# Two-layer trunk: gated, dilated and memory attention, product-key experts, layer norms

A Trainium2 kernel in Tile, and a series of changes to it. Each change is traced through the code, then its result is given.

The kernel carries 256 tokens, as two row tiles of 128, through two mixing layers and two product-key expert layers, each closed by a layer norm. Weights stream as blocks: `load` fills one of three `raw` tiles, `split` makes high and low parts in four `sh` and four `sl` slots, and `mm3` or `row_blocks` multiplies them on TensorE into PSUM. The expert layer computes all hidden units in four chunks `s["gh", c]`, multiplies them by gates built from one-hot matmuls, and accumulates the V product in `acc`. Gates of chunks 2 and 3 go through the DRAM tile `self.gates` and return in `back` tiles that reuse the `xTh` and `xTl` slots. `merge` and `weave` fix the order in which the code emits this work, and Tile adds the semaphores and slot waits.

## The inputs

The reference program's inputs, by name, type and shape:

~~~text
x: float32 [1, 256, 1024]
mem: float32 [1, 256, 1024]
a_w_in: float32 [1, 1024, 2576]
a_w_gate2: float32 [1, 16, 384]
a_b_gate: float32 [1, 384]
a_norm_g: float32 [1, 768]
b_w_in: float32 [1, 1024, 2560]
shared_w_kv: float32 [1024, 1536]
w_mem_kv: float32 [2, 1024, 512]
w_out: float32 [2, 1024, 1024]
ln_mix_g: float32 [2, 1024]
ln_mix_b: float32 [2, 1024]
ln_ffn_g: float32 [2, 1024]
ln_ffn_b: float32 [2, 1024]
peer_w_q: float32 [2, 1024, 2048]
peer_sub_keys: float32 [2, 2, 128, 128]
peer_u: float32 [2, 16384, 1024]
peer_v: float32 [2, 16384, 1024]
~~~

## The kernel

This version passes the check below. Parts that the changes do not touch are left out, as marked.

~~~python
import math
from contextlib import ExitStack
import concourse.bass as bass
import concourse.tile as tile
from concourse import mybir
from concourse.masks import make_identity
from concourse._compat import with_exitstack
F32 = mybir.dt.float32
F32R = mybir.dt.float32r
F16 = mybir.dt.float16
I32 = mybir.dt.int32
U32 = mybir.dt.uint32
AF = mybir.ActivationFunctionType
ALU = mybir.AluOpType
AX = mybir.AxisListType
PSUM = bass.MemoryType.PSUM
P = 128
D = 1024
T = 256
NT = 2
NC = 8
ALPHA = 4.0 ** 0.25
LN_EPS = 1e-5
HEAD_EPS = 1e-6
G_HEADS, G_DK, G_DV, G_RANK, G_CHUNK = 4, 96, 192, 16, 64
A_Q, A_K, A_V, A_R, A_G, A_M = 0, 384, 768, 1536, 2304, 2320
SLOTS = 6
HEADS, TOPK, KEYS = 8, 16, 128
CAND = 16 + 15 * 8
CH = 32
RAW, SPL = 3, 4
LOAD, SPLIT = 2, 3
LATE = 3
MS, GA, DE = 1, 1, 4
BETW = 2
WARM = (16, 5)
RT = 4
ABUF = 3
GSC = 2048.0
GS = 8
HEAD = 3
SLICE = 64
GHW = (1.14, 0.6, 0.6, 0.6)
class Trunk:
    def __init__(self, ctx, tc, args, out):
        self.ctx, self.tc, self.nc = ctx, tc, tc.nc
        self.a, self.out = args, out
        self.ev = []
        self.nw2 = self.nsplit = 0
        self.owed = []
        self.cons = ctx.enter_context(tc.tile_pool(name="cons", bufs=1))
        self.st = ctx.enter_context(tc.tile_pool(name="st", bufs=2))
        self.dr = ctx.enter_context(tc.tile_pool(name="dr", bufs=1, space=bass.MemoryType.DRAM))
    def do(self, f, *a):
        self.ev.append(("do", f, a, False, 0.0))
    def fill(self, weight, f, *a):
        self.ev.append(("do", f, a, True, weight))
    def free(self, k):
        self.ev.append(("free", k))
    def block(self, kind, src, use, part=0):
        self.ev.append(("blk", kind, src, use, part))
    def take(self):
        e, self.ev = self.ev, []
        return e
    @staticmethod
    def merge(main, side):
        whole = sum(e[4] for e in side)
        res, k, got = [], 0, 0.0
        for i, e in enumerate(main):
            res.append(e)
            while k < len(side) and got + side[k][4] / 2 <= (i + 1) * whole / len(main):
                got += side[k][4]
                res.append(side[k])
                k += 1
        return res + side[k:]
    @staticmethod
    def weave(main, plan):
        res, n = [], -1
        for e in main:
            res.append(e)
            if e[0] == "blk":
                n += 1
                for at, steps in plan:
                    if at == n:
                        res += steps
        return res
    def step(self, f, *a):
        return [("do", f, a, False, 0.0)]
    def drive(self, ev):
# ... lines 90 to 97 left out
        def load(upto):
            nonlocal loaded
            while loaded < min(len(loads), upto):
                raw[loaded] = self.load(loads[loaded][1], loads[loaded][2])
                loaded += 1
# ... lines 103 to 108 left out
        def splits(upto):
            nonlocal split
            while split < min(len(blocks), upto, caps[0] if caps else upto):
                load(unit[split] + 1)
                self.settle()
                done[split] = self.split(*blocks[split][1:3], raw[unit[split]], blocks[split][4])
                split += 1
# ... lines 116 to 145 left out
    def settle(self):
        for f in self.owed:
            f()
        self.owed = []
    def load(self, kind, src):
        nc = self.nc
        r = self.st.tile([P, 2 * D], F32, name="raw", tag="raw", bufs=RAW)
# ... lines 153 to 172 left out
    def split(self, kind, src, r, part):
# ... lines 174 to 185 left out
        def lo(*a):
            if kind[1:] == "d":
                self.owed.append(lambda: nc.vector.tensor_tensor(*a))
            else:
                (nc.vector if vector else nc.gpsimd).tensor_tensor(*a)
        if kind[0] == "u":
            l = self.st.tile([P, 8, 4, 32], F32R, name="ul", tag="sl", bufs=SPL)
            h = self.st.tile([P, 8, 4, 32], F32R, name="uh", tag="sh", bufs=SPL)
            t = self.st.tile([P, 8, 4, 32], F32, name="ut", tag="ut", bufs=2)
# ... lines 195 to 198 left out
        h = self.st.tile([P, D], F32R, name="vh", tag="sh", bufs=SPL)
        l = self.st.tile([P, D], F32R, name="vl", tag="sl", bufs=SPL)
# ... lines 201 to 205 left out
    def mm3(self, out, sh, sl, mh, ml, start, stop, skip=False):
        mm = self.nc.tensor.matmul
        mm(out, lhsT=sh, rhs=mh, start=start, stop=False, skip_group_check=skip)
        mm(out, lhsT=sh, rhs=ml, start=False, stop=False, skip_group_check=skip)
        mm(out, lhsT=sl, rhs=mh, start=False, stop=stop, skip_group_check=skip)
    def w(self, shape=None, name="w"):
        return self.pa.tile(shape or [P, 512], F32, name=name, tag="w", bufs=3 if self.wide else 4)
    def w2(self, shape=None, name="w2"):
        if "acc" in self.s:
            return self.w(shape, name)
        self.nw2 = (self.nw2 + 1) % 4
        if self.wide:
            return self.pa.tile(shape or [P, 512], F32, name=name, tag="acc%d" % (self.nw2 % 2), bufs=1)
        return self.pa.tile(shape or [P, 512], F32, name=name, tag="acc%d%d" % divmod(self.nw2, 2), bufs=1)
    def proj_t(self, x, src, kind="vc", evac=None, part=0, late=False):
        def use(wh, wl):
            xh, xl = x()
            ps = self.w(name="pt")[:wh.shape[2], :T]
            for c in range(NC):
                self.mm3(ps, wh[:, c], wl[:, c], xh[:, c], xl[:, c], c == 0, c == NC - 1)
            return lambda: evac(ps) if late else (evac(ps), None)[1]
        self.block(kind, src, use, part)
    def proj_n(self, x, src, evac):
        hold = {}
        def use(part, wh, wl):
            xh, xl = x()
            wh = wh.rearrange("p (c n) -> p c n", n=256)
            wl = wl.rearrange("p (c n) -> p c n", n=256)
            for t in range(NT):
                if part == 0:
                    hold[t] = self.w(name="pn")
                for c in range(4):
                    k = 4 * part + c
                    self.mm3(hold[t][:, :256], xh[:, k, P * t:P * t + P], xl[:, k, P * t:P * t + P],
                             wh[:, c], wl[:, c], k == 0, k == NC - 1)
            if part:
                return lambda: ([evac(t, hold[t][:, :256]) for t in range(NT)], None)[1]
        for part in range(2):
            self.block("vn", src, lambda h, l, part=part: use(part, h, l), part)
    def consts(self):
        nc, c = self.nc, self.cons
        self.ident = c.tile([P, P], F32, name="ident")
        make_identity(nc, self.ident)
        self.ident16 = c.tile([P, P], F16, name="ident16")
        nc.vector.tensor_copy(self.ident16, self.ident)
        self.eps_ln = c.tile([P, 1], F32, name="eps_ln")
        nc.vector.memset(self.eps_ln, LN_EPS)
        self.eps_hd = c.tile([P, 1], F32, name="eps_hd")
        nc.vector.memset(self.eps_hd, HEAD_EPS)
        self.keysT = c.tile([P, 2, P], F32, name="keysT")
        self.kmT = c.tile([P, 2, T], F32, name="kmT")
        self.vm = c.tile([P, NT, 256], F32, name="vm")
        self.away = self.dr.tile([P, CH, T], F32, name="away")
        self.gates = self.dr.tile([T // GS, P, 2, CH * GS], F32, name="later")
        self.spill = [self.dr.tile([T, D], F32, name=f"spill{i}") for i in range(3)]
    def root(self, s, v, scale, eps):
        n = v.shape[1]
        self.nc.scalar.activation(s[:, n:2 * n], v, AF.Sqrt, bias=eps, scale=scale)
    def newton(self, out, s, v, scale, eps):
        nc, n = self.nc, v.shape[1]
        ve, t, y = (s[:, n * k:n * k + n] for k in range(3))
# ... lines 267 to 278 left out
    def pair(self, pool, tag):
        return (pool.tile([P, NC, T], F32R, name=tag + "h", tag=tag + "h", bufs=1),
                pool.tile([P, NC, T], F32R, name=tag + "l", tag=tag + "l", bufs=1))
    def transposed(self, dst, src, t):
        nc = self.nc
        h, l = dst
# ... lines 285 to 291 left out
    def ln_load(self, g, b, n, tag):
# ... lines 293 to 296 left out
        else:
            r = s["ln"] = (s.pop("rows") if "rows" in s else
                           self.pl.tile([P, 7, D], F32, name="rows", tag=tag, bufs=3 if tag == "big" else 1))
# ... lines 300 to 304 left out
    def ln_parts(self, n, t):
        v = D if n == 1 else 256 * (2 if t == 0 else 3)
        return slice(0, v), slice(v, D)
    def ln_sums(self, n, t):
# ... lines 309 to 311 left out
        mv = s["mv", t] = self.cons.tile([P, 8], F32, name="mv", tag="mv", bufs=2)
# ... lines 313 to 322 left out
    def ln_side(self, n, t):
        nc, r, nm = self.nc, self.s["ln"], self.s["mv", t][:, 2:3]
        x, y, w = r[:, 2 + t], r[:, 4 + t], self.ln_parts(n, t)[1]
        nc.scalar.activation(y[:, w], x[:, w], AF.Identity, bias=nm)
        nc.gpsimd.tensor_tensor(y[:, w], y[:, w], r[:, 0, w], ALU.mult)
    def ln_root(self, n, t):
        nc, mv = self.nc, self.s["mv", t]
        rs = mv[:, 4:5]
        self.newton(rs, mv[:, 5:8], mv[:, 3:4], 1.0 / D, LN_EPS)
        y, w = self.s["ln"][:, 4 + t], self.ln_parts(n, t)[1]
        if n != 1:
            nc.scalar.activation(y[:, w], y[:, w], AF.Copy, scale=rs)
    def ln_norm(self, n, t):
        nc, s = self.nc, self.s
        r, mv = s["ln"], s.pop(("mv", t))
        x, y, b, rs = r[:, 2 + t], r[:, 4 + t], r[:, 1], mv[:, 4:5]
        v, w = self.ln_parts(n, t)
        if n % 2:
            if n != 1:
                nc.gpsimd.tensor_tensor(x[:, w], y[:, w], b[:, w], ALU.add)
            for p in [slice(0, 512), slice(512, v.stop)] if n == 3 and t else [v]:
                nc.vector.scalar_tensor_tensor(x[:, p], y[:, p], rs, b[:, p], op0=ALU.mult, op1=ALU.add)
            return
        x = x.rearrange("p (c i q) -> p i c q", c=8, q=32)
        for k in range(4):
            yk, bk = (a[:, 256 * k:256 * k + 256].rearrange("p (c q) -> p c q", q=32) for a in (y, b))
            if 256 * k < v.stop:
                nc.vector.scalar_tensor_tensor(x[:, k], yk, rs, bk, op0=ALU.mult, op1=ALU.add)
            else:
                nc.gpsimd.tensor_tensor(x[:, k], yk, bk, ALU.add)
    def warm(self, n):
        ps, h = self.w(name="warm"), self.s["catT"][0]
        for k in range(n):
            self.nc.tensor.matmul(ps, lhsT=h[:, 0, :P], rhs=h[:, 0:2], start=True, stop=True)
    def ln_turn(self, n, t):
        r = self.s["ln"]
        if t == 0:
            self.xT = self.pair(self.cons, "xT")
        self.transposed(self.xT, r[:, 2 + t], t)
    def ln_out(self, n, t):
        nc, r = self.nc, self.s["ln"]
        y = r[:, 2 + t]
        if n % 2 == 0:
            y = r[:, 4 + t]
            nc.scalar.activation(y.rearrange("p (i c q) -> p c i q", c=8, q=32),
                                 r[:, 2 + t].rearrange("p (c i q) -> p c i q", c=8, q=32), AF.Copy)
        for w in ([slice(0, 512), slice(512, D)] if n == 3 and t else [slice(0, D)]):
            (nc.sync if n == 3 else nc.scalar).dma_start(out=(self.out[0] if n == 3 else self.spill[n])[P * t:P * t + P, w], in_=y[:, w])
    def finish(self, n, between=None):
        self.do(self.ln_sums, n, 0)
        if n != 1:
            self.do(self.ln_side, n, 0)
        self.do(self.ln_root, n, 0)
        if n == 3:
            self.do(self.ln_norm, n, 0)
            self.do(self.ln_out, n, 0)
        self.do(lambda: [f() for f in self.s.pop("late")])
        if n % 2 == 0:
            self.do(self.warm, WARM[0])
        self.do(self.ln_sums, n, 1)
        if n != 3:
            self.do(self.ln_norm, n, 0)
        if n != 1:
            self.do(self.ln_side, n, 1)
        self.do(self.ln_root, n, 1)
        self.do(self.ln_norm, n, 1)
        self.do(self.s.pop, "acc")
        if n < 3:
            turns = [("do", self.ln_turn, (n, t), False, 0.0) for t in range(NT)]
            if between:
                head = self.take()
                between()
                self.ev = head + self.weave(self.take(), [(BETW, turns)])
            else:
                self.ev += turns[:1]
                self.do(self.warm, WARM[1])
                self.free(1)
                self.ev += turns[1:]
                self.free(2)
            self.do(self.ln_out, n, 0)
        self.do(self.ln_out, n, 1)
    def acc(self):
        if self.wide:
            both = [self.pa.tile([P, 2, 512], F32, name=f"acc{t}", tag=f"acc{t}", bufs=1) for t in range(NT)]
            return [[a[:, k] for k in range(2)] for a in both]
        return [[self.pa.tile([P, 512], F32, name=f"acc{t}{k}", tag=f"acc{t}{k}", bufs=1)
                 for k in range(2)] for t in range(NT)]
    def row_blocks(self, lhs, src, i, n, part=0, kind="v", late=LATE):
        mm = self.nc.tensor.matmul
        first, last = i == 0, i == n - 1
        def tile(ah, al, vh, vl, t):
            acc = self.s["acc"][t]
            steps = [(a, v, k, st, sp)
                     for a, v, st, sp in ((ah, vh, first, False), (ah, vl, False, False), (al, vh, False, last))
                     for k in range(2)]
            if last:
                steps.sort(key=lambda e: e[2])
            for a, v, k, st, sp in steps:
                mm(acc[k], lhsT=a[:, P * t:P * t + P], rhs=v[:, 512 * k:512 * k + 512], start=st, stop=sp)
        def use(vh, vl):
            ah, al = lhs()
            tile(ah, al, vh, vl, 0)
            if last:
                one = self.cons.tile([P, 1], F32, name="one", tag="one", bufs=1)
                self.nc.scalar.activation(one, self.eps_ln, AF.Sqrt)
            if i < n - late:
                tile(ah, al, vh, vl, 1)
            else:
                self.s.setdefault("late", []).append(lambda: tile(ah, al, vh, vl, 1))
        self.block(kind, src, use, part)
    def mem_start(self, x, pair):
        s = self.s
        s["memT"] = pair
        for t in range(NT):
            self.transposed(pair, x[:, t], t)
# ... lines 438 to 446 left out
    def mem_kv(self, l):
        nc, s = self.nc, self.s
        W = self.a["w_mem_kv"][l]
        for j in range(2):
            self.proj_t(lambda: s["memT"], W[:, :256], kind="vq", part=j,
                        evac=lambda ps, j=j: nc.scalar.activation(self.kmT[:, j], ps, AF.Copy))
        self.proj_n(lambda: s["memT"], W[:, 256:512],
                    lambda t, ps: nc.scalar.activation(self.vm[:, t], ps, AF.Copy))
    def mem_kv_plain(self, l):
        nc, s, mm = self.nc, self.s, self.nc.tensor.matmul
        W, hold = self.a["w_mem_kv"][l], {}
        def use_k(j, r):
            ps = self.w(name="pt")[:, :T]
            for c in range(NC):
                mm(ps, lhsT=r[:, c], rhs=s["memT"][:, c], start=c == 0, stop=c == NC - 1)
            return lambda: (nc.scalar.activation(self.kmT[:, j], ps, AF.Copy), None)[1]
        def use_v(part, r):
            for t in range(NT):
                if part == 0:
                    hold[t] = self.w(name="pn")
                for c in range(4):
                    k = 4 * part + c
                    mm(hold[t][:, :256], lhsT=s["memT"][:, k, P * t:P * t + P], rhs=r[:, c],
                       start=k == 0, stop=k == NC - 1)
            if part:
                return lambda: ([nc.scalar.activation(self.vm[:, t], hold[t][:, :256], AF.Copy)
                                 for t in range(NT)], None)[1]
        for j in range(2):
            self.block("fq", W[:, :256], lambda r, _, j=j: use_k(j, r), j)
        for part in range(2):
            self.block("fn", W[:, 256:512], lambda r, _, part=part: use_v(part, r), part)
    def mem_q(self, W):
        nc, s = self.nc, self.s
        def evac(j, ps):
            if j == 0:
                s["qmT"] = self.pl.tile([P, 2, T], F32, name="qmT")
            nc.scalar.activation(s["qmT"][:, j], ps, AF.Copy)
        for j in range(2):
            self.proj_t(lambda: self.xT, W, kind="vq", part=j, evac=lambda ps, j=j: evac(j, ps))
    def mem_attn(self, at):
        nc, s = self.nc, self.s
        def softmax(h):
            pl = self.pl
            j, b = divmod(h, 2)
            b *= 64
            sc = self.w2([P, NT, T], name="ms")
            for t in range(NT):
                nc.tensor.matmul(sc[:, t], lhsT=s["qmT"][b:b + 64, j, P * t:P * t + P],
                                 rhs=self.kmT[b:b + 64, j], start=True, stop=True)
            mx = pl.tile([P, 3, NT], F32, name="mmx", tag="mmx", bufs=2)
            nc.vector.tensor_reduce(mx[:, 0], sc, AX.X, ALU.max, negate=True)
            nc.vector.tensor_scalar(mx[:, 0], mx[:, 0], 0.125, None, op0=ALU.mult)
            p = pl.tile([P, NT, T], F32, name="mp", tag="mp", bufs=4)
            for t in range(NT):
                nc.scalar.activation(p[:, t], sc[:, t], AF.Exp, bias=mx[:, 0, t:t + 1], scale=0.125,
                                     accum_out=mx[:, 1, t:t + 1])
            nc.vector.reciprocal(mx[:, 2], mx[:, 1])
            for t in range(NT):
                nc.vector.tensor_scalar(p[:, t], p[:, t], mx[:, 2, t:t + 1], None, op0=ALU.mult)
            s["mp", h] = p
        def turn(h):
            p = s.pop(("mp", h))
            pt = self.w2([P, NT, T], name="mpt")
            for m in range(NT):
                for t in range(NT):
                    nc.tensor.transpose(pt[:, m, P * t:P * t + P], p[:, t, P * m:P * m + P], self.ident)
            pT = s["mpT", h] = self.pl.tile([P, NT, T], F32, name="mpT", tag="mpT", bufs=2)
            nc.scalar.activation(pT, pt, AF.Copy)
        def mix(j):
            po = self.w2(name="mo")
            for h in (2 * j, 2 * j + 1):
                pT = s.pop(("mpT", h))
                b = 64 * (h % 2)
                for m in range(NT):
                    nc.tensor.matmul(po[b:b + 64, :T], lhsT=self.vm[:, m, 64 * h:64 * h + 64], rhs=pT[:, m],
                                     start=m == 0, stop=m == 1)
            self.to_cat(6 + j, po[:, :T])
        return ([(at + h, self.step(softmax, h)) for h in range(4)]
                + [(at + 4, self.step(turn, 0) + self.step(turn, 1)), (at + 6, self.step(mix, 0)),
                   (at + 6, self.step(turn, 2) + self.step(turn, 3)), (at + 8, self.step(mix, 1))])
    def cat(self):
        s = self.s
        if "catT" not in s:
            s["catT"] = self.pair(self.pl, "mcT")
        return s["catT"]
    def to_cat(self, c, src):
        nc = self.nc
        h, l = self.cat()
        nc.scalar.activation(h[:, c], src, AF.Copy)
        nc.vector.tensor_tensor(l[:, c], src, h[:, c], ALU.subtract)
    def keys(self, l):
        nc = self.nc
        sk = self.pl.tile([P, 2, P], F32, name="sk")
# ... lines 540 to 546 left out
        def start():
            s["acc"] = self.acc()
            self.ln_load(a["ln_mix_g"][l], a["ln_mix_b"][l], 2 * l, "rows")
# ... lines 550 to 553 left out
    def layer_a(self):
        nc, s, a = self.nc, self.s, self.a
        W = a["a_w_in"][0]
        xT = lambda: self.xT
        H = G_HEADS
        def start():
            pl = self.pl
            r = s["x"] = pl.tile([P, 6, D], F32, name="rows")
# ... lines 562 to 565 left out
            s["w2"] = pl.tile([G_RANK, 384], F32, name="w2")
            nc.sync.dma_start(out=s["w2"], in_=a["a_w_gate2"][0])
            s["bg"] = pl.tile([1, 384], F32, name="bg")
            nc.sync.dma_start(out=s["bg"], in_=a["a_b_gate"])
            s["one"] = pl.tile([1, P], F32, name="one")
            nc.vector.memset(s["one"], 1.0)
            tri = s["tri"] = pl.tile([P, P], F32, name="tri")
# ... lines 573 to 579 left out
            s["gT"] = pl.tile([G_RANK, T], F32, name="gT")
            s["cum"] = pl.tile([G_DK, H, T], F32, name="cum")
            for n in ("ep", "em", "ee"):
                s[n] = pl.tile([G_DK, H, T], F32, name=n)
            s["ken"] = pl.tile([P, NT, H, G_DK], F32, name="ken")
            s["vv"] = pl.tile([P, NT, 768], F32, name="vv")
            s["rr"] = pl.tile([P, NT, 768], F32, name="rr")
            s["o"] = pl.tile([P, NT, 768], F32, name="o")
            s["at"] = pl.tile([P, NT, H, P], F32, name="at")
            s["S"] = pl.tile([G_DK, H, 3, G_DV], F32, name="S")
            s["L"] = pl.tile([P, NT, 384], F32, name="L")
            s["ng"] = pl.tile([P, 768], F32, name="ng")
        self.do(start)
        def more():
            for t in range(NT):
                nc.sync.dma_start(out=s["x"][:, 4 + t], in_=a["mem"][0, P * t:P * t + P])
        def norm_g():
            nc.sync.dma_start(out=s["ng"], in_=a["a_norm_g"][0].unsqueeze(0).to_broadcast([P, 768]))
        self.proj_t(xT, W[:, A_G:A_G + G_RANK], evac=lambda ps: nc.scalar.activation(s["gT"], ps, AF.Copy))
        def gate():
            e = self.pl.tile([P, NT, 384], F32, name="lse")
# ... lines 601 to 609 left out
        def decay():
# ... lines 611 to 626 left out
            dec = s["dec"] = self.pl.tile([G_DK, 4 * H], F32, name="dec")
# ... lines 628 to 654 left out
        def ken(t):
            ps = self.w2(name="kn")[:, :384].rearrange("p (h k) -> p h k", h=H)
            for h in range(H):
                nc.tensor.transpose(ps[:, h], s["ee"][:, h, P * t:P * t + P], self.ident[:G_DK, :G_DK])
            nc.scalar.activation(s["ken"][:, t], ps, AF.Copy)
# ... lines 660 to 676 left out
        def outs(t, h2):
# ... lines 678 to 689 left out
            ss = self.pl.tile([P, 5, 2], F32, name="ss", tag="ss", bufs=2)
# ... lines 691 to 699 left out
        def mixT(c):
            ps = self.w2(name="mx")
            for t in range(NT):
                nc.tensor.transpose(ps[:, P * t:P * t + P], s["o"][:, t, P * c:P * c + P], self.ident)
            self.to_cat(c, ps[:, :T])
        def silu(t, ps, j):
            r = s["rr"][:, t, 256 * j:256 * j + 256]
            nc.scalar.activation(r, ps, AF.Silu)
            nc.gpsimd.tensor_tensor(r, r, s["ng"][:, 256 * j:256 * j + 256], ALU.mult)
# ... lines 709 to 722 left out
    def layer_b(self):
        nc, s, a = self.nc, self.s, self.a
        W, KV = a["b_w_in"][0], a["shared_w_kv"]
        xT = lambda: self.xT
        def masks(t):
            pl, n = self.pl, P * (t + 1)
            m = s["mask", t] = pl.tile([P, 3, n], F32, name=f"mask{t}")
            d = pl.tile([P, T], I32, name="mi", tag="mi", bufs=2)[:, :n]
# ... lines 731 to 734 left out
            for g, dil in ((1, 4), (2, 16)):
                r = pl.tile([P, T], I32, name="mr", tag="mr", bufs=2)[:, :n]
                nc.vector.tensor_scalar(r, d, dil - 1, None, op0=ALU.bitwise_and)
                nc.vector.tensor_scalar(m[:, g], r, 0, -1e30, op0=ALU.not_equal, op1=ALU.mult)
        def causal(t):
            m, n = s["mask", t], P * (t + 1)
            for g in range(3):
                nc.gpsimd.affine_select(out=m[:, g], in_=m[:, g], pattern=[[-1, n]],
                                        compare_op=ALU.is_ge, fill=-1e30, base=P * t, channel_multiplier=1)
        def start():
            pl = self.pl
            s["kT"] = pl.tile([P, SLOTS, T], F32, name="kT")
            s["vv"] = pl.tile([P, NT, 768], F32, name="vv")
        self.do(start)
        self.mem_q(W[:, 2304:2560])
        for j in range(SLOTS):
            self.proj_t(xT, KV[:, P * (j - j % 2):P * (j - j % 2) + 256], kind="vq", part=j % 2,
                        evac=lambda ps, j=j: nc.scalar.activation(s["kT"][:, j], ps, AF.Copy))
        for j in range(3):
            self.proj_n(xT, KV[:, 768 + 256 * j:768 + 256 * j + 256],
                        lambda t, ps, j=j: nc.scalar.activation(s["vv"][:, t, 256 * j:256 * j + 256], ps, AF.Copy))
        def q_evac(j, g, ps):
            if g == 0:
                s["q", j] = self.pl.tile([P, 3, T], F32, name="qs", tag="qs", bufs=3)
            nc.scalar.activation(s["q", j][:, g], ps, AF.Copy)
        def scores(j, t):
            pl = self.pl
            if "rows" not in s and "acc" not in s:
                s["rows"] = pl.tile([P, 7, D], F32, name="rows")
# ... lines 764 to 773 left out
            sm = pl.tile([P, 3, T], F32, name="sm", tag="sm", bufs=3)
            sm = sm.rearrange("p g s -> p (g s)")[:, :3 * n].rearrange("p (g s) -> p g s", g=3)
            mx = pl.tile([P, 6], F32, name="dmx", tag="dmx", bufs=3)
            for i, (ps, g0, g1) in enumerate(groups):
                for g in range(g0, g1):
                    nc.tensor.matmul(ps[:, g - g0, :n], lhsT=q[:, g, P * t:P * t + P], rhs=s["kT"][:, j, :n],
                                     start=True, stop=True)
                nc.vector.tensor_tensor_reduce(
                    out=sm[:, g0:g1], in0=ps, in1=s["mask", t][:, g0:g1], scale=1.0, scalar=-3e38,
                    op0=ALU.add, op1=ALU.max, accum_out=mx[:, i:i + 1])
            if t:
                nc.vector.tensor_reduce(mx[:, 5:6], mx[:, 0:2], AX.X, ALU.max)
            scale = P ** -0.5
            nc.vector.tensor_scalar(mx[:, 2:3], mx[:, 5:6] if t else mx[:, 0:1], -scale, None, op0=ALU.mult)
            nc.scalar.activation(sm, sm, AF.Exp, bias=mx[:, 2:3], scale=scale, accum_out=mx[:, 3:4])
            s["p", j, t] = sm, mx
        def groups_up(j, t):
            sm, mx = s["p", j, t]
            both = self.pl.tile([P, T], F32, name="sg", tag="sg", bufs=3)[:, :P * (t + 1)]
            nc.vector.reciprocal(mx[:, 4:5], mx[:, 3:4])
            nc.vector.tensor_reduce(both, sm.rearrange("p g s -> p s g"), AX.X, ALU.add)
            s["p", j, t] = both, mx
        def scaled(j, t):
            both, mx = s["p", j, t]
            nc.scalar.activation(both, both, AF.Copy, scale=mx[:, 4:5])
            s["p", j, t] = both
        def turn(j):
            ps = self.w2([P, 3, P], name="dt")
            p0, p1 = s.pop(("p", j, 0)), s.pop(("p", j, 1))
            nc.tensor.transpose(ps[:, 0], p0, self.ident)
            for k in range(2):
                nc.tensor.transpose(ps[:, 1 + k], p1[:, P * k:P * k + P], self.ident)
            pT = s["pT", j] = self.pl.tile([P, 3, P], F32, name="dpT", tag="dpT", bufs=2)
            nc.scalar.activation(pT, ps, AF.Copy)
        def mix(j):
            pT = s.pop(("pT", j))
            po = self.w2(name="do")
# ... lines 811 to 819 left out
        self.w_out(1)
        step = self.step
        plan = [(4, step(masks, 0)), (6, step(causal, 0)), (9, step(masks, 1)), (11, step(causal, 1)),
                (13, step(self.keys, 1))] + self.mem_attn(3)
        for j in range(SLOTS):
            at = 17 + 3 * j
            plan += [(at, step(scores, j, 0)), (at + 1, step(groups_up, j, 0) + step(scores, j, 1)),
                     (at + 2, step(scaled, j, 0) + step(groups_up, j, 1)), (at + 3, step(scaled, j, 1)),
                     (at + 4, step(turn, j)), (at + 5, step(mix, j))]
        ev = self.weave(self.take(), plan)
        self.finish(2)
        return ev + self.take()
    def peer(self, l):
        nc, s, a = self.nc, self.s, self.a
        U, V = a["peer_u"][l], a["peer_v"][l]
        Wq = a["peer_w_q"][l]
        def start():
            pl = self.pl
            big = pl.tile([P, CH * T], F32, name="scr", tag="big", bufs=3)
# ... lines 839 to 841 left out
            s["gates"] = self.pa.tile([P, 4, T], F16, name="gates")
            s["io"] = pl.tile([P, P, 2], F16, name="io")
# ... lines 844 to 853 left out
        def q_evac(k, ps):
            qT = self.pl.tile([P, 2, T], F32, name="qT", tag="ah", bufs=ABUF)[:, 0]
            nc.scalar.activation(qT, ps, AF.Copy)
            def late():
                sp = self.w2([P, NT, P], name="sp")
                for t in range(NT):
                    nc.tensor.matmul(sp[:, t], lhsT=qT[:, P * t:P * t + P], rhs=self.keysT[:, k % 2],
                                     start=True, stop=True)
                nc.scalar.activation(s["sc"][:, :, k], sp, AF.Copy)
            return late
        for k in range(2 * HEADS):
            j = P * (k // 2 * 2)
            self.proj_t(lambda: self.xT, Wq[:, j:j + 2 * P], kind="vp",
                        evac=lambda ps, k=k: q_evac(k, ps), part=k % 2, late=True)
        e_q = self.take()
        def top(group, n):
            for vals, idx, x in group:
# ... lines 871 to 874 left out
                if n in (0, 3):
                    nc.vector.max(vals[:, o], x)
                else:
                    nc.vector.max_index(idx[:, o], vals[:, o], x)
        def route1(t, k, n):
            r = s["r"]
            top([(r["tv"][:, j], r["ti"][:, j], s["sc"][:, t, j]) for j in (k, k + 1)], n)
# ... lines 882 to 893 left out
        def route3(t, h, n):
            r = s["r"]
            top([(r["bv"][:, j], r["bj"][:, j], s["cand"][:, j]) for j in (h, h + 1)], n)
# ... lines 897 to 903 left out
        def bits(t, k):
            if k == 0:
                s["bits"] = self.w2([P, 8, P], name="bits").bitcast(U32)
            for b in range(k, k + 4):
                nc.vector.tensor_scalar(s["bits"][:, b], s["r"]["bj"].rearrange("p h k -> p (h k)"), 1 << b, None,
                                        op0=ALU.bitwise_and)
        def spread(p, h):
            tf = s["r"]["tf"].rearrange("p (h a) i -> p h a i", a=2)
            nc.scalar.activation(s["look"][:, p, h:h + 4], tf[:, h:h + 4, p, :8].unsqueeze(3).to_broadcast([P, 4, 8, 16]),
                                 AF.Copy)
# ... lines 914 to 916 left out
            def pick(n, other):
                b = {8: 3, 4: 2, 2: 1, 1: 0}[n]
                b = b + 3 if p == 0 else 7 if b == 3 else b
                bit = s["bits"][:, b].rearrange("p (h k) -> p h k", h=8).unsqueeze(2)
                nc.vector.copy_predicated(look[:, :, :n], bit.to_broadcast([P, 8, n, 16]), other)
# ... lines 922 to 941 left out
        def route7(t):
            g = s["r"]["g"]
            for k in range(4):
                nc.tensor.transpose(s["gates"][:, k, P * t:P * t + P], g[:, k].rearrange("p a b -> p (a b)"),
                                    self.ident16)
        def behind(t):
            self.fill(0.2, route7, t)
        for t in range(NT):
            for k in range(0, 16, 2):
                for n in range(5):
                    self.fill(0.42, route1, t, k, n)
                if t and k == RT:
                    behind(0)
            self.fill(1.4, route2, t)
            for h in range(0, 8, 2):
                for n in range(5):
                    self.fill(0.42, route3, t, h, n)
            self.fill(0.3, route4, t)
            self.fill(0.5, bits, t, 0)
            for p in range(2):
                for h in (0, 4):
                    self.fill(0.3, spread, p, h)
            self.fill(0.5, bits, t, 4)
            self.fill(0.7, route6, t, 0)
            self.fill(0.8, route5, t, 0, 0)
            self.fill(0.3, route6, t, 1)
            for k in range(1, 6):
                self.fill((0.8, 0.5, 0.5)[k % 3], route5, t, k // 3, k % 3)
        self.fill(4.0, lambda: None)
        behind(1)
        e_r = self.take()
        def away(k, hp):
            e = self.pl.tile([P, 2, T], F32, name="hs", tag="ah", bufs=ABUF)
            nc.scalar.activation(e, hp, AF.Gelu)
            nc.scalar.dma_start(out=self.away[:, k - 1:k + 1], in_=e)
        def back():
            g = s["gh", 3] = self.pl.tile([P, CH, T], F32, name="gh3", tag="big", bufs=3)
            for k in range(0, CH, 8):
                nc.scalar.dma_start(out=g[:, k:k + 8], in_=self.away[:, k:k + 8])
        def h_use(i, uh, ul):
            c, k = divmod(i, CH)
            if k == 0 and c < 3:
                s["gh", c] = self.pl.tile([P, CH, T], F32, name=f"gh{c}", tag="big", bufs=3)
            if i % 2 == 0:
                s["hp"] = self.w([P, 2, T], name="hp")
            ps = s["hp"][:, i % 2]
            xh, xl = self.xT
            for d in range(NC):
                self.mm3(ps, uh[:, d], ul[:, d], xh[:, d], xl[:, d], d == 0, d == NC - 1)
            if i % 2:
                hp = s["hp"]
                if c < 3:
                    return lambda: (nc.scalar.activation(s["gh", c][:, k - 1:k + 1], hp, AF.Gelu), None)[1]
                return lambda: away(k, hp)
        e_h = []
        for c in range(4):
            for k in range(CH):
                i = CH * c + k
                j = P * (i // 2 * 2)
                self.block("u", U[j:j + 2 * P], lambda h, l2, i=i: h_use(i, h, l2), i % 2)
            e_h.append(self.take())
        n2 = GS // 2
        def g_hot(t0, k):
            g = s["gates"][:, :, t0:t0 + GS].rearrange("p k (u t) -> p k u t", t=2)
            io = s["io"][:, None, :, :].to_broadcast([P, n2, P, 2])
            def of(k):
                return g[:, k].unsqueeze(2).to_broadcast([P, n2, P, 2])
            if k == 0:
                ob = self.pl.tile([P, n2, P, 2], F16, name="ob", tag="ob", bufs=2)
                nc.vector.tensor_tensor(ob, of(3), io, ALU.is_equal)
                s["hot", t0] = ob, self.pl.tile([P, 2, n2, P, 2], F16, name="oa", tag="oa", bufs=2)
                return
            oa = s["hot", t0][1]
            if k == 1:
                nc.vector.tensor_tensor(oa[:, 0], of(2), io, ALU.is_equal)
            else:
                nc.vector.tensor_tensor(oa[:, 3 - k], of(3 - k), oa[:, 0], ALU.mult)
        def g_sum(t0):
            ob, oa = s.pop(("hot", t0))
            ps = self.w2([P, GS, P], name="gg")
            for k in range(GS):
                u, v = divmod(k, 2)
                for j in range(2):
                    nc.tensor.matmul(ps[:, k], lhsT=ob[:, u, :, v], rhs=oa[:, j, u, :, v], start=j == 0, stop=j == 1)
            s["gg", t0] = ps
        def g_mul(t0):
            ps = s.pop(("gg", t0))
            e = self.pl.tile([P, 2, CH, GS], F32, name="gs", tag="ah", bufs=ABUF)
            for c in range(2):
                gh = s["gh", c][:, :, t0:t0 + GS]
                nc.vector.tensor_tensor(gh, gh, ps[:, :, CH * c:CH * c + CH].rearrange("p t a -> p a t"), ALU.mult)
            nc.scalar.activation(e, ps[:, :, 2 * CH:].rearrange("p t (c a) -> p c a t", c=2), AF.Copy)
            nc.scalar.dma_start(out=self.gates[t0 // GS], in_=e.rearrange("p c a t -> p c (a t)"))
        def g_back(c, u):
            n = SLICE // GS
            g = self.cons.tile([P, n, GS * CH], F32, name="back", tag="xTl" if u % 2 else "xTh", bufs=1)
            s["back", u] = g
            nc.scalar.dma_start(out=g, in_=self.gates[n * u:n * u + n, :, c - 2].rearrange("g p x -> p g x"))
        def g_late(c, u, k):
            g = s["back", u].rearrange("p g (a t) -> p a g t", a=CH)[:, :, 4 * k:4 * k + 4]
            t0 = SLICE * u + 32 * k
            gh = s["gh", c][:, :, t0:t0 + 32].rearrange("p a (g t) -> p a g t", t=GS)
            nc.vector.tensor_tensor(gh, gh, g, ALU.mult)
        def fills(*f):
            return [("do", f[0], f[1:], True, 0.0)]
        plan = []
        for n in range(T // GS):
            t0, b = GS * n, 2 * n - HEAD
            plan.append((b, fills(g_hot, t0, 0) + fills(g_hot, t0, 1)))
            plan.append((b + 1, (fills(g_mul, t0 - GS) if n else []) + fills(g_hot, t0, 2) + fills(g_hot, t0, 3)
                         + fills(g_sum, t0)))
        plan.append((T // GS * 2 - HEAD + 1, fills(g_mul, T - GS)))
        e_b = []
        pieces = [(c, u) for c in (2, 3) for u in range(T // SLICE)]
        for n, (c, u) in enumerate(pieces):
            if n < 2:
                self.fill(1.0, g_back, c, u)
            if n == 1:
                self.fill(3.0, lambda: None)
            if n == 0:
                continue
            for k in range(SLICE // 32):
                self.fill(1.0, g_late, *pieces[n - 1], k)
            self.fill(1.0, lambda: None)
            if n + 1 < len(pieces):
                self.fill(1.0, g_back, *pieces[n + 1])
            if u == 0:
                e_b.append(self.take())
        for k in range(SLICE // 32):
            self.fill(1.0, g_late, *pieces[-1], k)
        self.fill(3.0, lambda: None)
        e_b.append(self.take())
        def a_split(i):
            c, k = divmod(i, CH)
            if i == 0:
                s["acc"] = self.acc()
            if l == 0 and i == 3 * CH + 6:
                self.mem_turn(*s.pop("mem"))
            if l == 0 and i == 3 * CH + 2:
                x = self.st.tile([P, 2 * D], F32, name="memx", tag="raw", bufs=RAW)
                x = x.rearrange("p (t d) -> p t d", t=NT)
                nc.sync.dma_start(out=x, in_=a["mem"][0].rearrange("(t p) d -> p t d", p=P))
                s["mem"] = x, self.pl.tile([P, NC, T], F32, name="memT1", tag="big", bufs=3)
            if i == 3 * CH:
                self.ln_load(a["ln_ffn_g"][l], a["ln_ffn_b"][l], 2 * l + 1, "big")
            g = s["gh", c][:, k:k + 2]
            h = self.pl.tile([P, 2, T], F32R, name="ah", tag="ah", bufs=ABUF)
            lo = self.st.tile([P, 4, T], F32R, name="al", tag="ut", bufs=2)[:, :2]
            nc.scalar.activation(h, g, AF.Copy, scale=1.0 / GSC)
            nc.vector.scalar_tensor_tensor(lo, g, 1.0 / GSC, h, op0=ALU.mult, op1=ALU.subtract)
            for n in range(2):
                s["a", i + n] = (h[:, n], lo[:, n])
        e_v = []
        for c in range(4):
            for k in range(CH):
                i = CH * c + k
                if k == 0:
                    self.fill(0.5, a_split, i)
                if k % 2 and k + 1 < CH:
                    self.fill(0.5, a_split, i + 1)
                j = P * (i // 2 * 2)
                self.row_blocks(lambda i=i: s.pop(("a", i)), V[j:j + 2 * P], i, 128, i % 2,
                                "vd" if i % 4 or i > 120 else "v", LATE + l)
            e_v.append(self.take())
        ev = e_q[:9] + self.merge(e_q[9:] + e_h[0] + e_h[1], e_r)
        ev += e_h[2] + e_h[3]
        n = sum(e[0] == "blk" for e in ev) - 2 * CH
        ev = self.weave(ev, [(n + at, steps) for at, steps in plan])
        ev += e_v[0][:2] + self.merge(e_v[0][2:] + [("do", back, (), True, 0.0)] + e_v[1][:-4], e_b[0]) + e_v[1][-4:]
        ev += self.merge(e_v[2][:-4], e_b[1]) + e_v[2][-4:] + e_v[3]
        self.finish(2 * l + 1, (lambda: self.mem_kv_plain(1)) if l == 0 else None)
        return ev + self.take()
    def phase(self, name, ev):
        hold = {}
        def enter():
            hold["cm"] = self.tc.tile_pool(name=name, bufs=1, reuse_waits="tile")
            self.pl = hold["cm"].__enter__()
            self.wide = name[0] == "p" and name[1:].isdigit()
            hold["ps"] = self.tc.tile_pool(name="s" + name, bufs=1, space=PSUM, reuse_waits="tile")
            self.pa = hold["ps"].__enter__()
        def leave():
            hold["ps"].__exit__(None, None, None)
            hold["cm"].__exit__(None, None, None)
            self.s.clear()
        return [("do", enter, (), False, 0.0)] + ev + [("do", leave, (), False, 0.0)]
# ... lines 1127 to 1139 left out
def trunk(ctx: ExitStack, tc: tile.TileContext, out: bass.AP, **args):
    Trunk(ctx, tc, args, out).build()
_INS = ['x', 'mem', 'a_w_in', 'a_w_gate2', 'a_b_gate', 'a_norm_g', 'b_w_in', 'shared_w_kv', 'w_mem_kv', 'w_out',
        'ln_mix_g', 'ln_mix_b', 'ln_ffn_g', 'ln_ffn_b', 'peer_w_q', 'peer_sub_keys', 'peer_u', 'peer_v']
_OUTS = [((1, 256, 1024), 'float32')]
def kernel(**inputs):
# ... lines 1146 to 1152 left out
    for name in _INS:
        a = _np.ascontiguousarray(inputs[name])
        arrays[f"in_{name}_dram"] = a
        args[name] = nc.dram_tensor(f"in_{name}_dram", a.shape, _mybir.dt.from_np(a.dtype),
                                    kind="ExternalInput").ap()
    for i, (shape, dtype) in enumerate(_OUTS):
        dt = _mybir.dt.from_np(_np.dtype(dtype))
        args["out"] = nc.dram_tensor(f"out_{i}_dram", shape, dt, kind="ExternalOutput").ap()
# ... lines 1161 to 1166 left out
~~~

## The check

Each version is built for the chip and then run in the instruction-level simulator with its race detector on. The run must end, and the outputs must be finite and agree with the reference within bounds. A version can fail by a data race (a PSUM bank conflict among them), a semaphore race, a deadlock, NaN or inf, wrong values, a read of memory that it has not written, or a refusal by the build. The simulator fills memory that was never written with NaN and refuses most reads of bytes that still belong to an earlier tile. Tile gives a tile its slot at its first write; tiles of one tag take their slots in the order in which the code first writes them, while other ready work may be reordered; a deadlock over slots is found when the kernel is built.

## Change 1, to the kernel above

~~~diff
--- before.py
+++ after.py
@@ -40,6 +40,7 @@
 GS = 8
 HEAD = 3
 SLICE = 64
+HERE = 160
 GHW = (1.14, 0.6, 0.6, 0.6)
 class Trunk:
     def __init__(self, ctx, tc, args, out):
@@ -1052,7 +1053,7 @@
                          + fills(g_sum, t0)))
         plan.append((T // GS * 2 - HEAD + 1, fills(g_mul, T - GS)))
         e_b = []
-        pieces = [(c, u) for c in (2, 3) for u in range(T // SLICE)]
+        pieces = [(c, u) for c in (2, 3) for u in range(T // SLICE) if c == 3 or SLICE * u < HERE]
         for n, (c, u) in enumerate(pieces):
             if n < 2:
                 self.fill(1.0, g_back, c, u)
@@ -1061,7 +1062,8 @@
             if n == 0:
                 continue
             for k in range(SLICE // 32):
-                self.fill(1.0, g_late, *pieces[n - 1], k)
+                if pieces[n - 1][0] == 3 or SLICE * pieces[n - 1][1] + 32 * k < HERE:
+                    self.fill(1.0, g_late, *pieces[n - 1], k)
             self.fill(1.0, lambda: None)
             if n + 1 < len(pieces):
                 self.fill(1.0, g_back, *pieces[n + 1])
~~~

The change adds HERE = 160 and limits the pieces of chunk 2, and the g_late calls on them, to token columns below HERE, leaving g_mul and g_back as they were. Two things are to be checked: whether every column of s["gh", 2] is multiplied by its gate before a_split reads it, and whether g_back for piece (3, 0) can obtain its xTh slot after piece (2, 2).

`g_mul` loops `for c in range(2)`, so it multiplies chunks 0 and 1 only, and chunk 2 gets its gates from `g_late` alone. The filter keeps pieces (2, 0), (2, 1) and (2, 2), and the new `if` drops the half of (2, 2) that starts at 128 + 32 = 160. Columns 160 to 255 would reach `a_split` ungated, but a build that stops comes before any value.

`g_back` asks for `xTh` whenever `u` is even, and `bufs=1` gives one slot. Pieces (2, 2) and (3, 0) now adjoin. At n = 2 the loop emits `g_back` on (3, 0); `g_late` on (2, 2) follows at n = 3, with `a_split(50)` and `a_split(52)` merged between them.

The `nc.scalar` DMA waits for the slot, the `a_split` activation queues behind it, the `nc.vector` `scalar_tensor_tensor` waits for that `h`, and `g_late`, whose read must free `xTh`, queues behind that. The circle closes. The low parts of later "vd" blocks run on `nc.vector` too and queue behind the same instruction; every pair of V blocks has a "vd" block, so its `raw` tile is not split to the end, and the three `raw` slots stay taken.

Verdict: it deadlocks.

Result: the version deadlocked.

~~~text
DeadlockException: Deadlock detected!
Tile back_8663 (needed by I-8664, InstDMACopy from kernel.py::1040) is waiting for a slot of tag 'xTh' of pool 'cons' (bufs=1); all of that tag's slots are held by back_8373.
Tile raw_8743 (needed by I-8744, InstDMACopy from kernel.py::161) is waiting for a slot of tag 'raw' (without tag= or offset=, a tile's tag is its name) of pool 'st' (bufs=3); all of that tag's slots are held by raw_8626, raw_8666, raw_8704.
If the tiles on a line above must be live at the same time, raise bufs= for their tag or give some of them another tag.
  line 1163, in kernel: with _tile.TileContext(nc) as tc:
~~~

## Change 2, to the kernel above

~~~diff
--- before.py
+++ after.py
@@ -373,9 +373,6 @@
         if n != 1:
             self.do(self.ln_side, n, 0)
         self.do(self.ln_root, n, 0)
-        if n == 3:
-            self.do(self.ln_norm, n, 0)
-            self.do(self.ln_out, n, 0)
         self.do(lambda: [f() for f in self.s.pop("late")])
         if n % 2 == 0:
             self.do(self.warm, WARM[0])
~~~

The change deletes from finish the block that, for n equal to 3, calls ln_norm and ln_out on row tile 0 ahead of the late matmuls. Two things are to be checked: whether ln_norm and ln_out are each reached for row tile 0 when n is 3, so that all rows of out are stored, and whether the mv tiles of both row tiles fit the two slots of their tag.

In `finish`, `ln_norm` on row tile 0 now stands in one place, under `if n != 3:`, so for n = 3 it is not called. `ln_out` on row tile 0 stands only inside `if n < 3:`. What stays for n = 3 is `self.do(self.ln_out, n, 1)`, whose DMAs store `self.out[0]` at `P * t:P * t + P` with t = 1, in two column halves. That covers rows 128 to 255. Rows 0 to 127, half of the output, have no store.

`ln_sums` makes one `mv` tile per row tile, under tag "mv" with `bufs=2`. Row tile 0 uses the first and row tile 1 the second, so two slots suffice. The missing `s.pop(("mv", t))` for t = 0 leaves a dictionary key, which `self.s.clear()` removes, and it holds no slot after the last access.

No instruction waits for the deleted calls, so the kernel builds and ends. The first half of `out` is memory that was never written, which the simulator has filled with NaN.

Verdict: it produces NaN or inf.

Result: the version produced NaN or inf.

~~~text
output 0 (1, 256, 1024): relative error nan (under 2e-2 is asked for); farthest at (0, 0, 0): nan for 1.722796082496643; 131072 of 262144 elements are not finite
~~~

## Change 3, to the kernel above

~~~diff
--- before.py
+++ after.py
@@ -40,6 +40,7 @@
 GS = 8
 HEAD = 3
 SLICE = 64
+HERE = 160
 GHW = (1.14, 0.6, 0.6, 0.6)
 class Trunk:
     def __init__(self, ctx, tc, args, out):
@@ -1026,17 +1027,20 @@
             s["gg", t0] = ps
         def g_mul(t0):
             ps = s.pop(("gg", t0))
+            there = 3 if t0 >= HERE else 2
             e = self.pl.tile([P, 2, CH, GS], F32, name="gs", tag="ah", bufs=ABUF)
-            for c in range(2):
+            for c in range(there):
                 gh = s["gh", c][:, :, t0:t0 + GS]
                 nc.vector.tensor_tensor(gh, gh, ps[:, :, CH * c:CH * c + CH].rearrange("p t a -> p a t"), ALU.mult)
-            nc.scalar.activation(e, ps[:, :, 2 * CH:].rearrange("p t (c a) -> p c a t", c=2), AF.Copy)
-            nc.scalar.dma_start(out=self.gates[t0 // GS], in_=e.rearrange("p c a t -> p c (a t)"))
+            k = there - 2
+            nc.scalar.activation(e[:, k:], ps[:, :, there * CH:].rearrange("p t (c a) -> p c a t", a=CH), AF.Copy)
+            nc.scalar.dma_start(out=self.gates[t0 // GS][:, k:], in_=e[:, k:].rearrange("p c a t -> p c (a t)"))
         def g_back(c, u):
             n = SLICE // GS
-            g = self.cons.tile([P, n, GS * CH], F32, name="back", tag="xTl" if u % 2 else "xTh", bufs=1)
+            g = self.cons.tile([P, n, GS * CH], F32, name="back", tag="xTl" if pieces.index((c, u)) % 2 else "xTh", bufs=1)
             s["back", u] = g
-            nc.scalar.dma_start(out=g, in_=self.gates[n * u:n * u + n, :, c - 2].rearrange("g p x -> p g x"))
+            m = min(n, HERE // GS - n * u) if c == 2 else n
+            nc.scalar.dma_start(out=g[:, :m], in_=self.gates[n * u:n * u + m, :, c - 2].rearrange("g p x -> p g x"))
         def g_late(c, u, k):
             g = s["back", u].rearrange("p g (a t) -> p a g t", a=CH)[:, :, 4 * k:4 * k + 4]
             t0 = SLICE * u + 32 * k
@@ -1052,7 +1056,7 @@
                          + fills(g_sum, t0)))
         plan.append((T // GS * 2 - HEAD + 1, fills(g_mul, T - GS)))
         e_b = []
-        pieces = [(c, u) for c in (2, 3) for u in range(T // SLICE)]
+        pieces = [(c, u) for c in (2, 3) for u in range(T // SLICE) if c == 3 or SLICE * u < HERE]
         for n, (c, u) in enumerate(pieces):
             if n < 2:
                 self.fill(1.0, g_back, c, u)
@@ -1061,7 +1065,8 @@
             if n == 0:
                 continue
             for k in range(SLICE // 32):
-                self.fill(1.0, g_late, *pieces[n - 1], k)
+                if pieces[n - 1][0] == 3 or SLICE * pieces[n - 1][1] + 32 * k < HERE:
+                    self.fill(1.0, g_late, *pieces[n - 1], k)
             self.fill(1.0, lambda: None)
             if n + 1 < len(pieces):
                 self.fill(1.0, g_back, *pieces[n + 1])
~~~

The change makes g_mul gate chunk 2 in place for t0 at or above HERE, and narrows the gates store, g_back and g_late to match, alternating the back tags by piece index. Two things are to be checked: whether s["gh", 2] is fully written before g_mul first multiplies it, and whether g_late reads only back groups that g_back loaded, gating each column exactly once.

`e_q` has 16 blocks and `e_h` 128, so `n` is 144 - 64 = 80, the first block of chunk 2; its last is 111. `g_mul` for t0 = 160 is planned with group 21 at 2 * 21 - 3 + 1 = 40, behind block 120, nine blocks later. The Gelu that `h_use` returns as a lambda lags by at most one block, because in the passing kernel `g_mul(0)` already multiplies chunk 1 behind block 80, one after that chunk's end. All writes of `s["gh", 2]` therefore precede in code, and Tile orders the multiply after them.

From t0 = 160, `there` is 3: twelve groups gate columns 160 to 255 in place, and k = 1 stores only chunk 3's gates. `g_back` on (2, 2) loads m = min(8, 20 - 16) = 4 groups; `g_late` with k = 0 reads exactly those, and the `if` drops k = 1. On chunk 2, `g_late` thus covers columns 0 to 159, once each.

Pieces n - 1 and n + 1 share a tag, and `g_late` on the former is emitted before `g_back` on the latter, so one slot per tag suffices.

Verdict: it passes the check.

Result: the version passed the check.

## Change 4, to the kernel above

~~~diff
--- before.py
+++ after.py
@@ -373,17 +373,15 @@
         if n != 1:
             self.do(self.ln_side, n, 0)
         self.do(self.ln_root, n, 0)
-        if n == 3:
-            self.do(self.ln_norm, n, 0)
-            self.do(self.ln_out, n, 0)
         self.do(lambda: [f() for f in self.s.pop("late")])
         if n % 2 == 0:
             self.do(self.warm, WARM[0])
         self.do(self.ln_sums, n, 1)
-        if n != 3:
-            self.do(self.ln_norm, n, 0)
+        self.do(self.ln_norm, n, 0)
         if n != 1:
             self.do(self.ln_side, n, 1)
+        if n == 3:
+            self.do(self.ln_out, n, 0)
         self.do(self.ln_root, n, 1)
         self.do(self.ln_norm, n, 1)
         self.do(self.s.pop, "acc")
@@ -407,7 +405,7 @@
             return [[a[:, k] for k in range(2)] for a in both]
         return [[self.pa.tile([P, 512], F32, name=f"acc{t}{k}", tag=f"acc{t}{k}", bufs=1)
                  for k in range(2)] for t in range(NT)]
-    def row_blocks(self, lhs, src, i, n, part=0, kind="v", late=LATE):
+    def row_blocks(self, lhs, src, i, n, part=0, kind="v"):
         mm = self.nc.tensor.matmul
         first, last = i == 0, i == n - 1
         def tile(ah, al, vh, vl, t):
@@ -422,10 +420,10 @@
         def use(vh, vl):
             ah, al = lhs()
             tile(ah, al, vh, vl, 0)
-            if last:
+            if i == n - LATE:
                 one = self.cons.tile([P, 1], F32, name="one", tag="one", bufs=1)
                 self.nc.scalar.activation(one, self.eps_ln, AF.Sqrt)
-            if i < n - late:
+            if i < n - LATE:
                 tile(ah, al, vh, vl, 1)
             else:
                 self.s.setdefault("late", []).append(lambda: tile(ah, al, vh, vl, 1))
@@ -782,21 +780,15 @@
                     out=sm[:, g0:g1], in0=ps, in1=s["mask", t][:, g0:g1], scale=1.0, scalar=-3e38,
                     op0=ALU.add, op1=ALU.max, accum_out=mx[:, i:i + 1])
             if t:
-                nc.vector.tensor_reduce(mx[:, 5:6], mx[:, 0:2], AX.X, ALU.max)
+                nc.vector.tensor_tensor(mx[:, 0:1], mx[:, 0:1], mx[:, 1:2], ALU.max)
             scale = P ** -0.5
-            nc.vector.tensor_scalar(mx[:, 2:3], mx[:, 5:6] if t else mx[:, 0:1], -scale, None, op0=ALU.mult)
+            nc.vector.tensor_scalar(mx[:, 2:3], mx[:, 0:1], -scale, None, op0=ALU.mult)
             nc.scalar.activation(sm, sm, AF.Exp, bias=mx[:, 2:3], scale=scale, accum_out=mx[:, 3:4])
-            s["p", j, t] = sm, mx
-        def groups_up(j, t):
-            sm, mx = s["p", j, t]
-            both = self.pl.tile([P, T], F32, name="sg", tag="sg", bufs=3)[:, :P * (t + 1)]
             nc.vector.reciprocal(mx[:, 4:5], mx[:, 3:4])
-            nc.vector.tensor_reduce(both, sm.rearrange("p g s -> p s g"), AX.X, ALU.add)
-            s["p", j, t] = both, mx
-        def scaled(j, t):
-            both, mx = s["p", j, t]
-            nc.scalar.activation(both, both, AF.Copy, scale=mx[:, 4:5])
-            s["p", j, t] = both
+            nc.vector.tensor_tensor(sm[:, 0], sm[:, 0], sm[:, 1], ALU.add)
+            nc.vector.tensor_tensor(sm[:, 0], sm[:, 0], sm[:, 2], ALU.add)
+            nc.scalar.activation(sm[:, 0], sm[:, 0], AF.Copy, scale=mx[:, 4:5])
+            s["p", j, t] = sm[:, 0]
         def turn(j):
             ps = self.w2([P, 3, P], name="dt")
             p0, p1 = s.pop(("p", j, 0)), s.pop(("p", j, 1))
@@ -823,9 +815,8 @@
                 (13, step(self.keys, 1))] + self.mem_attn(3)
         for j in range(SLOTS):
             at = 17 + 3 * j
-            plan += [(at, step(scores, j, 0)), (at + 1, step(groups_up, j, 0) + step(scores, j, 1)),
-                     (at + 2, step(scaled, j, 0) + step(groups_up, j, 1)), (at + 3, step(scaled, j, 1)),
-                     (at + 4, step(turn, j)), (at + 5, step(mix, j))]
+            plan += [(at, step(scores, j, 0)), (at + 1, step(scores, j, 1)), (at + 4, step(turn, j)),
+                     (at + 5, step(mix, j))]
         ev = self.weave(self.take(), plan)
         self.finish(2)
         return ev + self.take()
@@ -998,7 +989,7 @@
             for k in range(CH):
                 i = CH * c + k
                 j = P * (i // 2 * 2)
-                self.block("u", U[j:j + 2 * P], lambda h, l2, i=i: h_use(i, h, l2), i % 2)
+                self.block("ud" if c > 1 and i % 8 == 3 else "u", U[j:j + 2 * P], lambda h, l2, i=i: h_use(i, h, l2), i % 2)
             e_h.append(self.take())
         n2 = GS // 2
         def g_hot(t0, k):
@@ -1101,7 +1092,7 @@
                     self.fill(0.5, a_split, i + 1)
                 j = P * (i // 2 * 2)
                 self.row_blocks(lambda i=i: s.pop(("a", i)), V[j:j + 2 * P], i, 128, i % 2,
-                                "vd" if i % 4 or i > 120 else "v", LATE + l)
+                                "vd" if i % 4 else "v")
             e_v.append(self.take())
         ev = e_q[:9] + self.merge(e_q[9:] + e_h[0] + e_h[1], e_r)
         ev += e_h[2] + e_h[3]
~~~

The change reorders the last layer norm, fixes the late count at LATE, moves the Sqrt preload, folds the softmax group sum into sm, and alters which U and V blocks defer their low part. Two things are to be checked: whether three sm slots suffice when sm[:, 0] lives until turn, and whether each deferred "ud" low part is emitted before a matmul reads ul.

`sm` tiles share tag "sm" with `bufs=3`. `scores(j, 0)` and `scores(j, 1)` stand at 17 + 3j and 18 + 3j, `scores(j + 1, 0)` at 20 + 3j, and `turn(j)` at 21 + 3j, so three tiles are live before `turn(j)`. `scores(j + 1, 1)` also falls on 21 + 3j, but `weave` walks `plan` in order and emits `turn(j)` first. Its transposes are the last reads of both tiles of j, so the fourth tile waits only for earlier work.

`lo` tests `kind[1:] == "d"`, so "ud" puts its subtract on `self.owed`, the list that "vd" uses. `splits` calls `self.settle()` before it splits the following block, and every "ud" block, i = 67 to 123 in steps of 8, has one. `ul` therefore takes its slot in block order. `splits` advances by block count and not by kind, so a "ud" block lies as far ahead of its matmuls as the "vd" blocks whose `vl` the kernel already reads.

For n = 3, `ln_norm` and `ln_out` are still called once per row tile.

Verdict: it passes the check.

Result: the version passed the check.

## Change 5, on top of change 3

~~~diff
--- before.py
+++ after.py
@@ -1037,7 +1037,7 @@
             nc.scalar.dma_start(out=self.gates[t0 // GS][:, k:], in_=e[:, k:].rearrange("p c a t -> p c (a t)"))
         def g_back(c, u):
             n = SLICE // GS
-            g = self.cons.tile([P, n, GS * CH], F32, name="back", tag="xTl" if pieces.index((c, u)) % 2 else "xTh", bufs=1)
+            g = self.cons.tile([P, n, GS * CH], F32, name="back", tag="xTl" if u % 2 else "xTh", bufs=1)
             s["back", u] = g
             m = min(n, HERE // GS - n * u) if c == 2 else n
             nc.scalar.dma_start(out=g[:, :m], in_=self.gates[n * u:n * u + m, :, c - 2].rearrange("g p x -> p g x"))
~~~

The change picks the tag of the back tile by the parity of u instead of by the position of the piece in pieces. Two things are to be checked: whether g_back for piece (3, 0) can obtain the xTh slot while g_late on piece (2, 2) comes later in the code, and whether s["back", u] still names the intended piece's tile at each g_late.

`pieces` holds (2, 0), (2, 1), (2, 2) and then (3, 0) to (3, 3). By the parity of `u`, positions 2 and 3 both take `xTh`, which has `bufs=1`. `g_back` on (3, 0) is emitted at n = 2, and the read of piece (2, 2), `g_late` with k = 0, at n = 3. `merge` spreads a weight of 16 over 91 main events, which puts `a_split(50)` and `a_split(52)` between the two.

The `nc.scalar` DMA of (3, 0) waits for the slot that (2, 2) holds until that `g_late`. The Trainium skill's page "PSUM — Partial Sum Buffer" gives ScalarE and VectorE strict FIFO queues. The activation of `a_split(50)` stands behind the DMA, its `scalar_tensor_tensor` on `nc.vector` needs that `h`, and `g_late` stands behind it. The circle closes; the low parts of later "vd" blocks queue on `nc.vector` behind it as well, every pair of V blocks has one, and three `raw` tiles that are not split to the end block the next load.

`s["back", 0]` is rebound at n = 2, after `g_late` on (2, 0) at n = 1, and (2, 2) uses `s["back", 2]`. The names are right; the slot is missing.

Verdict: it deadlocks.

Result: the version deadlocked.

~~~text
DeadlockException: Deadlock detected!
Tile back_8675 (needed by I-8676, InstDMACopy from kernel.py::1043) is waiting for a slot of tag 'xTh' of pool 'cons' (bufs=1); all of that tag's slots are held by back_8385.
Tile raw_8755 (needed by I-8756, InstDMACopy from kernel.py::161) is waiting for a slot of tag 'raw' (without tag= or offset=, a tile's tag is its name) of pool 'st' (bufs=3); all of that tag's slots are held by raw_8638, raw_8678, raw_8716.
If the tiles on a line above must be live at the same time, raise bufs= for their tag or give some of them another tag.
  line 1166, in kernel: with _tile.TileContext(nc) as tc:
~~~

## Change 6, on top of change 3

~~~diff
--- before.py
+++ after.py
@@ -423,10 +423,10 @@
         def use(vh, vl):
             ah, al = lhs()
             tile(ah, al, vh, vl, 0)
-            if last:
+            if i == n - LATE:
                 one = self.cons.tile([P, 1], F32, name="one", tag="one", bufs=1)
                 self.nc.scalar.activation(one, self.eps_ln, AF.Sqrt)
-            if i < n - late:
+            if i < n - LATE:
                 tile(ah, al, vh, vl, 1)
             else:
                 self.s.setdefault("late", []).append(lambda: tile(ah, al, vh, vl, 1))
~~~

The change makes row_blocks ignore its late argument in favour of LATE and issues the Sqrt into one at block n - LATE instead of at the last block. Two things are to be checked: whether every block's matmuls for row tile 1 are issued exactly once and in start-to-stop order, and whether the earlier write of one leaves every other activation's result unaffected.

With n = 128 and `LATE` = 3, `i < n - LATE` issues row tile 1 at once for blocks 0 to 124, and the `else` appends blocks 125, 126 and 127 to `s["late"]`, which `finish` pops and calls once, in order. The branches exclude each other. `st` is true only at block 0 and `sp` only at block 127, the end of that list, and the Trainium skill's TensorE page has MATMULs start and complete in program order. The deferred operands fit: three of four `sh` and `sl` slots, and two `a_split` pairs in three `ah` and two `ut` slots.

`one` is a [P, 1] tile that no printed line reads, and its Sqrt only reads `self.eps_ln`. `i == n - LATE` holds at a single block, as `last` did, so the number of writes is unchanged. Only the active table set can differ earlier. The skill's page "ScalarE: Activation LUTs" has the back end put a load before every activation that needs one, and copy is in every set, so each later activation evaluates its own function.

Verdict: it passes the check.

Result: the version passed the check.

## Change 7, on top of change 3

~~~diff
--- before.py
+++ after.py
@@ -1065,8 +1065,7 @@
             if n == 0:
                 continue
             for k in range(SLICE // 32):
-                if pieces[n - 1][0] == 3 or SLICE * pieces[n - 1][1] + 32 * k < HERE:
-                    self.fill(1.0, g_late, *pieces[n - 1], k)
+                self.fill(1.0, g_late, *pieces[n - 1], k)
             self.fill(1.0, lambda: None)
             if n + 1 < len(pieces):
                 self.fill(1.0, g_back, *pieces[n + 1])
@@ -1106,7 +1105,7 @@
                     self.fill(0.5, a_split, i + 1)
                 j = P * (i // 2 * 2)
                 self.row_blocks(lambda i=i: s.pop(("a", i)), V[j:j + 2 * P], i, 128, i % 2,
-                                "vd" if i % 4 or i > 120 else "v", LATE + l)
+                                "vd" if i % 4 else "v")
             e_v.append(self.take())
         ev = e_q[:9] + self.merge(e_q[9:] + e_h[0] + e_h[1], e_r)
         ev += e_h[2] + e_h[3]
~~~

The change calls g_late on both halves of every piece, and has the V blocks use the default late count and defer low parts only where i % 4 is nonzero. Two things are to be checked: whether g_late on piece (2, 2) touches only loaded back groups and columns g_mul has not gated, and whether the last V blocks' low parts are written before their matmuls.

`g_back` on (2, 2) computes m = min(8, 160 // 8 - 8 * 2) = 4, and its DMA writes `g[:, :m]`, groups 0 to 3. The piece has index 2, so its tile takes `xTh`, the slot that piece (2, 0) held. Without the `if`, `g_late(2, 2, 1)` is emitted too, and its slice `4 * k:4 * k + 4` takes groups 4 to 7. No DMA wrote them in this tile, and their bytes still belong to the tile of (2, 0). The `tensor_tensor` that reads `g` is refused there; a chip would use the gates of tokens 32 to 63.

The same instruction holds a second fault: it targets columns 160 to 191, which `g_mul` gated in place with `there` = 3. The operand read is met before any second product.

Among V blocks above 120 only i = 124 is a multiple of 4, so it alone becomes "v", with its low part issued inside `split`. Blocks 125 to 127 remain "vd", and their row tile 1 stays deferred under `LATE` = 3. That place holds, but the read does not.

Verdict: it reads memory that it has not written, or goes out of bounds.

Result: the version read memory that it had not written, or went out of bounds.

~~~text
RuntimeError: Attempt to read data for sbuf tensor back_8358 (id: 893) accessed memory that's potentially conflicting with
  - back_7804 (line 1040, id: 791)
~~~
